# A change to a kernel

A Trainium2 kernel in raw Bass. Each change is traced through the code before it is run; then its result is given, and at the end why.

## The inputs

From the reference program:

~~~python
D_MODEL = 1024
BATCH = 1
SEQ = 256
DEPTH = 2
CHUNK = 64
N_MIXERS = 2
POOL_WINDOWS = (2, 4, 8, 16)
N_POOL_GROUPS = len(POOL_WINDOWS)
POOL_GROUP_DIM = D_MODEL // N_POOL_GROUPS
HEAD_DIM = 64
N_HEADS = D_MODEL // HEAD_DIM
Q_BLOCK = 128
D_FF_DENSE = ((8 * D_MODEL // 3 + 127) // 128) * 128
N_EXPERTS = 8
TOP_K = 2
D_FF_EXPERT = 7 * D_MODEL // 2
RMS_EPS = 1e-6
N_POOL_LAYERS = (DEPTH + 1) // 2
N_ATTN_LAYERS = DEPTH // 2
N_DENSE_LAYERS = (DEPTH + 1) // 2
N_MOE_LAYERS = DEPTH // 2
NEG_INF = -1e30
kernel_name = "hybrid_pool_fox_moe_trunk"
_drawn_inputs = setup_inputs
def setup_inputs(seed: int = 0) -> dict:
    key = jax.random.key(seed)
    ks = jax.random.split(key, 16)
    D, H = D_MODEL, N_HEADS
    def nrm(k, shape, fan_in):
        return jax.random.normal(k, shape, jnp.float32) * (fan_in ** -0.5)
    x = jax.random.normal(ks[0], (BATCH, SEQ, D), jnp.float32)
    norm_g = 1.0 + 0.05 * jax.random.normal(ks[1], (DEPTH, 4, D), jnp.float32)
    pool_w = nrm(ks[2], (N_POOL_LAYERS, N_POOL_GROUPS, POOL_GROUP_DIM, POOL_GROUP_DIM), POOL_GROUP_DIM)
    pool_scale = 1.0 + 0.1 * jax.random.normal(ks[3], (N_POOL_LAYERS, D), jnp.float32)
    attn_w_in = nrm(ks[4], (N_ATTN_LAYERS, D, 3 * D + H), D)
    attn_b_f = 3.0 + 0.5 * jax.random.normal(ks[5], (N_ATTN_LAYERS, H), jnp.float32)
    attn_w_out = nrm(ks[6], (N_ATTN_LAYERS, D, D), D)
    ffn_w_gate = nrm(ks[7], (N_DENSE_LAYERS, D, D_FF_DENSE), D)
    ffn_w_up = nrm(ks[8], (N_DENSE_LAYERS, D, D_FF_DENSE), D)
    ffn_w_down = nrm(ks[9], (N_DENSE_LAYERS, D_FF_DENSE, D), D_FF_DENSE)
    moe_w_router = nrm(ks[10], (N_MOE_LAYERS, D, N_EXPERTS), D)
    moe_w_gate = nrm(ks[11], (N_MOE_LAYERS, N_EXPERTS, D, D_FF_EXPERT), D)
    moe_w_up = nrm(ks[12], (N_MOE_LAYERS, N_EXPERTS, D, D_FF_EXPERT), D)
    moe_w_down = nrm(ks[13], (N_MOE_LAYERS, N_EXPERTS, D_FF_EXPERT, D), D_FF_EXPERT)
    return {"x": x, "norm_g": norm_g, "pool_w": pool_w, "pool_scale": pool_scale,
            "attn_w_in": attn_w_in, "attn_b_f": attn_b_f, "attn_w_out": attn_w_out,
            "ffn_w_gate": ffn_w_gate, "ffn_w_up": ffn_w_up, "ffn_w_down": ffn_w_down,
            "moe_w_router": moe_w_router, "moe_w_gate": moe_w_gate,
            "moe_w_up": moe_w_up, "moe_w_down": moe_w_down}
def setup_inputs(seed=0):
    import zlib
    import numpy as np
    out = dict(_drawn_inputs(seed))
    spreads = {}
    factors = {}
    for name, (base, spread) in spreads.items():
        noise = np.random.default_rng([zlib.crc32(name.encode()), seed]).standard_normal(out[name].shape)
        drawn = base * np.exp(spread * noise) if base else spread * noise
        out[name] = __import__('jax').numpy.asarray(drawn.astype(out[name].dtype))
    for name, factor in factors.items():
        out[name] = (out[name] * factor).astype(out[name].dtype)
    return out
~~~

## The kernel

This version passes the check below. Parts that the changes do not touch are left out, as marked.

~~~python
from contextlib import ExitStack
import numpy as np
import concourse.bass as bass
from concourse import mybir
P = 128
D = 1024
KB = D // P
T = 256
TB = T // P
HALF = 512
POOL_WINDOWS = (2, 4, 8, 16)
POOL_G = len(POOL_WINDOWS)
H = 16
HD = D // H
F_DENSE = 2816
FG = 256
N_FG = F_DENSE // FG
E = 8
# ... lines 19 to 25 left out
FFN_U0 = 1
V_U0 = FFN_U0 + 3 * N_FG
QK_U0 = V_U0 + 4
OUT_U0 = QK_U0 + H // 2
MOE_U0 = OUT_U0 + 4
ROUND_UNITS = 6 * N_EG
SELECT_STEPS = 11
X_ROUNDS = 3
C_IDENT = 0
C_TRI = 128
# ... lines 36 to 39 left out
C_ALL = 1024
# ... lines 41 to 44 left out
    for tb in range(TB):
        for i, to in enumerate((sel, sel2)):
# ... lines 47 to 49 left out
    for tb in range(TB):
# ... lines 51 to 57 left out
    for tb in range(TB):
# ... lines 59 to 66 left out
def trunk(nc, x_d, norm_g, pool_w, pool_scale, w_in, b_f, w_out, ffn_gate, ffn_up, ffn_down,
# ... lines 68 to 75 left out
    with ExitStack() as ctx:
        def sb(name, shape, dt=f32):
            return ctx.enter_context(nc.sbuf_tensor(name, shape, dt))
        def sem(name):
            return ctx.enter_context(nc.semaphore(name))
# ... lines 81 to 84 left out
        xn = sb("xn", [P, TB, D])
        h_hi = sb("h_hi", [P, KB, T], f32r)
        h_lo = sb("h_lo", [P, KB, T], f32r)
        with nc.sbuf_tensor("o_hi", [P, KB, T], f32r) as o_hi:
            pass
        y = sb("y", [P, TB, D])
        gain = sb("gain", [P, 2, D])
        consts = sb("consts", [P, C_ALL])
        sums = sb("sums", [P, 8, TB, 2])
        root_t = sb("root_t", [P, 5, TB])
        rstd = sb("rstd", [P, 8, TB])
        silu = sb("silu", [P, HALF])
        act = sb("act", [P, HALF])
        aT_hi = sb("aT_hi", [P, HALF], f32r)
        aT_lo = sb("aT_lo", [P, HALF], f32r)
# ... lines 100 to 107 stand in the diff
                return attn.enter_context(nc.sbuf_tensor(name, shape, dt))
            head_row = sa("head_row", [H, H, P])
            v = sa("v", [P, TB, D])
            qk = sa("qk", [P, 2 * T])
# ... lines 112 to 121 stand in the diff
            den = sa("den", [P, H // 2, 4])
            rden = sa("rden", [P, H // 2, 4])
        ye = sb("ye", [P, D])
        sel = sb("sel", [P, TB, P])
# ... lines 126 to 131 stand in the diff
        topf = sb("topf", [P, TB, 2])
        gate = sb("gate", [P, TB, 2])
        gtmp = sb("gtmp", [P, TB, 3])
# ... lines 135 to 145 left out
        bank = [ctx.enter_context(nc.psum_tensor(f"bank{i}", [P, HALF], f32)) for i in range(8)]
        ident = consts[:, C_IDENT:C_IDENT + P]
# ... lines 148 to 150 left out
        unit_used = sem("unit_used")
# ... lines 152 to 154 left out
        heads_in = sem("heads_in")
        small_in = sem("small_in")
        gain_first = [sem("gain_first0"), sem("gain_first1")]
        gain_in = [sem("gain_in0"), sem("gain_in1")]
        out_in = sem("out_in")
        sq_done = sem("sq_done")
        dve = sem("dve")
        xn_done = sem("xn_done")
        tr_done = sem("tr_done")
        h_hi_done = sem("h_hi_done")
# ... lines 165 to 170 stand in the diff
        aT_psum = sem("aT_psum")
        aT_hi_done = sem("aT_hi_done")
        aT_lo_done = sem("aT_lo_done")
        small_hi = sem("small_hi")
        small_lo = sem("small_lo")
        f_psum = sem("f_psum")
# ... lines 177 to 184 stand in the diff
        k_done = sem("k_done")
        s_psum = sem("s_psum")
        mx_done = sem("mx_done")
        exp_done = sem("exp_done")
        p_done = sem("p_done")
        pT_psum = sem("pT_psum")
        pT_done = sem("pT_done")
# ... lines 192 to 197 stand in the diff
        m_done = sem("m_done")
        rank_psum = sem("rank_psum")
        rtab_done = sem("rtab_done")
# ... lines 201 to 209 left out
        acc_done = sem("acc_done")
# ... lines 211 to 220 left out
        def u_gate(g):
            return FFN_U0 + (0 if g == 0 else 3 * g - 1 + 0)
        def u_up(g):
            return u_gate(g) + 1
        def u_down(g):
            return FFN_U0 + (3 * g + 4 if g < N_FG - 1 else 3 * g + 2)
        def j_gate(g):
            return 0 if g == 0 else 6 * g - 2
        def j_up(g):
# ... lines 230 to 235 stand in the diff
            if phase == 0:
                return t[:, 2 * b:2 * b + 2, :]
            return t[:, 4 * (b % 2):4 * (b % 2) + 4, (b // 2) * P:(b // 2 + 1) * P]
# ... lines 239 to 242 left out
        def _(sp):
            def rows(w, first, blocks, col, n):
                return w[first * P:(first + blocks) * P, col:col + n].rearrange("(b p) n -> p b n", p=P)
            def load(u, src, n):
                if u >= RAW_SLOTS:
                    sp.wait_ge(lo_ready, u - RAW_SLOTS + 1)
                sp.dma_start(part(raw, u % RAW_SLOTS, n), src).then_inc(raw_in[u % RAW_SLOTS], 16)
            for tb in range(TB):
                sp.dma_start(x[:, tb, :], x_d[0, tb * P:(tb + 1) * P, :]).then_inc(x_in[tb], 16)
# ... lines 252 to 260 stand in the diff
                    elif u == u_up(g):
                        load(u, rows(ffn_up[0], 0, KB, g * FG, FG), FG)
                    elif u == u_down(g):
# ... lines 264 to 295 left out
            rounds = sp.value_load(rtab_i[0:1, 0:1], min_val=E, max_val=E + X_ROUNDS)
# ... lines 297 to 305 left out
        def _(sc):
            def split_hi(slot, raw_slot, arrived, used):
                sc.wait_ge(raw_in[raw_slot], arrived)
                if used is not None:
                    sc.wait_ge(unit_used, used)
                nc.scalar.activation(w_hi[:, slot, :], raw[:, raw_slot, :], ACT.Copy).then_inc(hi_ready, 1)
            def hi(u):
# ... lines 313 to 328 stand in the diff
            for tb in range(TB):
                sc.wait_ge(x_in[tb], 16)
                squares(0, tb)
            hi(0)
# ... lines 333 to 343 stand in the diff
            def silu_group(q, used):
                sc.wait_ge(unit_used, used)
                if q is not None:
                    sc.wait_ge(act_done, q)
                nc.scalar.activation(silu[:, :], bank[0][:, :], ACT.Silu).then_inc(silu_done, 1)
            def aT_high(q):
                sc.wait_ge(aT_psum, q)
# ... lines 351 to 354 left out
            for g in range(N_FG):
                if g < N_FG - 1:
# ... lines 357 to 359 left out
                    if g > 0:
                        sc.wait_ge(unit_used, u_down(g - 1) + 1)
                    aT_high(g + 1)
                    hi(u_down(g) + 1)
                else:
                    hi(V_U0)
# ... lines 366 to 383 stand in the diff
                sc.wait_ge(unit_used, V_U0 + 2 * half + 2)
                for tb in range(TB):
                    nc.scalar.activation(v[:, tb, half * HALF:(half + 1) * HALF], bank[4 + 2 * half + tb][:, :],
                                         ACT.Copy).then_inc(v_done, 1)
# ... lines 388 to 398 left out
            for j in range(H // 2):
# ... lines 400 to 407 left out
                for i in range(2):
                    for b in range(TB):
                        sc.wait_ge(mx_done, 2 * j + i + 1)
                        nc.scalar.activation(logit[:, i, b * P:(2 * b + 1) * P], logit[:, i, b * P:(2 * b + 1) * P],
                                             ACT.Exp, bias=nmx[:, j, 2 * i + b:2 * i + b + 1],
                                             accum_out=den[:, j, 2 * i + b:2 * i + b + 1]).then_inc(exp_done, 1)
            pT_copy(H // 2 - 1)
# ... lines 415 to 427 stand in the diff
                sc.wait_ge(he_psum, r1)
                for i in range(2):
                    nc.scalar.activation(h_hi[:, 4 * i:4 * i + 4, 0:P], bank_blocks(3, 6 + i),
                                         ACT.Copy).then_inc(he_hi_done, 1)
            he_hi(1)
            sc.wait_ge(rtab_done, 1)
            rounds = sc.value_load(rtab_i[0:1, 0:1], min_val=E, max_val=E + X_ROUNDS)
            with sc.Fori(0, rounds) as r:
# ... lines 436 to 444 left out
                for g in range(N_EG):
# ... lines 446 to 457 left out
                    else:
                        hi_e(j_down(g))
                        hi_e(j_down(g) + 1)
                        sc.wait_ge(unit_used, used(j_down(g - 1) + 1))
# ... lines 462 to 464 left out
                he_hi(r + 2)
                sc.wait_ge(unit_used, used(ROUND_UNITS - 1))
                nc.scalar.activation(ye[:, 0:HALF], bank[4][:, :], ACT.Copy).then_inc(ye_act, 1)
# ... lines 468 to 478 stand in the diff
            def link(ins):
                steps[0] += 1
                ins.then_inc(dve, 1)
                ve.wait_ge(dve, steps[0])
            def split_lo(slot, raw_slot, ready):
                ve.wait_ge(hi_ready, ready)
                nc.vector.tensor_tensor(w_lo[:, slot, :], raw[:, raw_slot, :], w_hi[:, slot, :].bitcast(f32),
# ... lines 486 to 554 stand in the diff
                                        ALU.subtract).then_inc(small_lo, 1)
            def gated(q, used):
                ve.wait_ge(silu_done, q)
                ve.wait_ge(unit_used, used)
                ve.wait_ge(aT_psum, q - 1) if not isinstance(q, int) or q > 1 else None
                nc.vector.tensor_tensor(act[:, :], silu[:, :], bank[1][:, :], ALU.mult).then_inc(act_done, 1)
            def aT_low(q):
                ve.wait_ge(aT_hi_done, q)
# ... lines 563 to 566 left out
            for g in range(N_FG):
                if g < N_FG - 1:
# ... lines 569 to 572 left out
                    gated(g + 2, u_up(g + 1) + 1)
                else:
# ... lines 575 to 594 stand in the diff
            def out_lo(j):
                ve.wait_ge(o_hi_done, j + 1)
                nc.vector.tensor_tensor(o_lo[:, j, :], bank[6][:, 0:T], o_hi[:, j, :].bitcast(f32),
                                        ALU.subtract).then_inc(o_lo_done, 1)
            for j in range(H // 2):
                lo(QK_U0 + j + 2)
                ve.wait_ge(q_done, j + 1)
# ... lines 602 to 606 left out
                for i in range(2):
# ... lines 608 to 616 left out
                    nc.vector.tensor_scalar(nmx[:, j, 2 * i:2 * i + 2], mx[:, j, 2 * i:2 * i + 2], -1.0, None,
                                            ALU.mult).then_inc(mx_done, 1)
                for i in range(2):
                    ve.wait_ge(exp_done, 4 * j + 2 * i + 2)
                    link(nc.vector.reciprocal(rden[:, j, 2 * i:2 * i + 2], den[:, j, 2 * i:2 * i + 2]))
                    for b in range(TB):
                        lt = logit[:, i, b * P:(2 * b + 1) * P]
                        step = nc.vector.tensor_scalar(lt, lt, rden[:, j, 2 * i + b:2 * i + b + 1], None, ALU.mult)
                    step.then_inc(p_done, 1)
# ... lines 626 to 645 stand in the diff
            for tb in range(TB):
                step = nc.vector.max_index(topi[:, tb, :], top[:, tb, :], lg[:, tb, :])
            link(step)
            link(nc.vector.tensor_copy(topf[:, :, :], topi[:, :, 0:2]))
            nc.vector.tensor_tensor(gtmp[:, :, 0:1], top[:, :, 1:2], top[:, :, 0:1], ALU.subtract).then_inc(gap_done, 1)
# ... lines 651 to 696 left out
            with ve.Fori(0, rounds) as r:
# ... lines 698 to 724 left out
                nc.vector.tensor_copy(ye[:, HALF:D], bank[5][:, :]).then_inc(ye_dve, 1)
                with ve.If(r < rounds - 1):
                    lo_e(ROUND_UNITS + 1)
                ve.wait_ge(sc_psum, r + 1)
                ve.wait_ge(acc_done, r * 4 + 2)
                for tb in range(TB):
                    for half in range(2):
                        cols = slice(half * HALF, (half + 1) * HALF)
# ... lines 733 to 739 stand in the diff
            def three(out, a_hi, a_lo, b_hi, b_lo, first, last):
                mm(out, a_hi, b_hi, start=first, stop=False)
                mm(out, a_hi, b_lo, start=False, stop=False)
                return mm(out, a_lo, b_hi, start=False, stop=last)
            def weights(u, n):
# ... lines 745 to 759 stand in the diff
            for k in range(KB):
                at = bank[k // 2]
# ... lines 762 to 768 left out
            hi, lo = weights(0, FG)
            for tb in range(TB):
                tok = slice(tb * P, (tb + 1) * P)
                for g in range(POOL_G):
                    to = bank[4 + 2 * tb + g // 2][:, (g % 2) * FG:(g % 2 + 1) * FG]
                    for i in range(2):
                        k = 2 * g + i
# ... lines 776 to 800 stand in the diff
                    pe.wait_ge(silu_done, g + 1)
                    ffn_in(u_gate(g + 1), bank[0])
# ... lines 803 to 806 left out
                hi, lo = weights(u_down(g), D)
                for tb in range(TB):
                    for half in range(2):
                        cols = slice(half * HALF, (half + 1) * HALF)
                        for f in range(2):
                            tok = slice(f * T + tb * P, f * T + (tb + 1) * P)
                            step = three(bank[4 + 2 * tb + half][:, :], aT_hi[:, tok], aT_lo[:, tok],
                                         hi[:, f, cols], lo[:, f, cols], g == 0 and f == 0, g == N_FG - 1 and f == 1)
# ... lines 815 to 844 stand in the diff
                for i in range(2):
                    pe.wait_ge(p_done, 2 * j + i + 1)
# ... lines 847 to 850 left out
                    nc.tensor.transpose(bank[4 + i][:, 2 * P:3 * P], logit[:, i, 2 * P:3 * P], ident).then_inc(pT_psum, 1)
                if j > 0:
                    pe.wait_ge(o_lo_done, j)
                for i in range(2):
                    pe.wait_ge(pT_done, 2 * j + i + 1)
                    c = (2 * j + i) * HD
                    to = bank[6][i * HD:(i + 1) * HD, :]
# ... lines 858 to 860 left out
            for j in range(H // 2):
                hi, lo = weights(QK_U0 + j, T)
# ... lines 863 to 866 left out
                for i in range(2):
                    for k in range(KB):
                        cols = slice(i * P, (i + 1) * P)
# ... lines 870 to 876 left out
                for i in range(2):
# ... lines 878 to 880 left out
                    for b in range(TB):
                        to = bank[1 + i][:, b * P:b * P + (b + 1) * P]
                        mm(to, qk[h0:h0 + HD, b * P:(b + 1) * P], qk[h0:h0 + HD, T:T + (b + 1) * P],
                           start=True, stop=False)
                        step = mm(to, head_row[:, 2 * j + i, :], ncT[:, 0:(b + 1) * P], start=False, stop=True)
                    step.then_inc(s_psum, 1)
# ... lines 887 to 914 stand in the diff
            mm(bank[5][:, 0:E], before, mboth[:, 0, :], start=True, stop=True)
            mm(bank[5][:, E:2 * E], ones, mboth[:, 0, :], start=True, stop=False)
            mm(bank[5][:, E:2 * E], before, mboth[:, 1, :], start=False, stop=True)
            mm(bank[5][:, 2 * E:3 * E], ones, mboth[:, 0, :], start=True, stop=False)
            mm(bank[5][:, 2 * E:3 * E], ones, mboth[:, 1, :], start=False, stop=True).then_inc(rank_psum, 1)
# ... lines 920 to 928 left out
            rounds = pe.value_load(rtab_i[0:1, 0:1], min_val=E, max_val=E + X_ROUNDS)
            with pe.Fori(0, rounds) as r:
# ... lines 931 to 934 left out
                def expert_in(j, to):
                    for i in range(2):
                        hi, lo = weights_e(j + i, HALF)
# ... lines 938 to 952 left out
                for g in range(N_EG):
# ... lines 954 to 965 left out
                    for i in range(2):
                        hi, lo = weights_e(j_down(g) + i, D)
                        for half in range(2):
                            cols = slice(half * HALF, (half + 1) * HALF)
# ... lines 970 to 979 left out
                for tb in range(TB):
                    for half in range(2):
                        step = mm(bank[4 + 2 * tb + half][:, :], gselT[:, tb * P:(tb + 1) * P],
                                  ye[:, half * HALF:(half + 1) * HALF], start=True, stop=True)
# ... lines 984 to 1004 stand in the diff
                po.wait_ge(gT_psum, r + 1)
                po.wait_ge(sel_done, r + 1)
# ... lines 1007 to 1010 left out
def _constants():
# ... lines 1012 to 1021 left out
    tok = np.arange(T)
    bands = np.zeros((P, POOL_G, 3 * P), np.float32)
# ... lines 1024 to 1044 left out
~~~

## The check

Each version is built for the chip and then run in the instruction-level simulator with its race detector on. The run must end, and the outputs must be finite and agree with the reference within bounds. A version can fail by a data race, a semaphore race, a deadlock, NaN or inf, wrong values, a read of memory that it has not written, or a refusal by the build. The simulator fills memory that was never written with NaN and refuses most reads of bytes that still belong to an earlier tile.

## Change 1, to the kernel above

~~~diff
--- before.py
+++ after.py
@@ -100,8 +100,9 @@
         small_w = sb("small_w", [P, KB, H + E])
         wf2 = sb("wf2", [P, KB, 2 * H], f32r)
         wr2 = sb("wr2", [P, KB, 2 * E], f32r)
-        bf = sb("bf", [P, H])
-        with nc.sbuf_tensor("bands", [P, POOL_G, 3 * P], f32) as bands:
+        bf = sb("bf", [H, 1])
+        with nc.sbuf_tensor("bands", [P, POOL_G, 3 * P], f32) as bands, \
+                nc.sbuf_tensor("scale", [P, D], f32) as scale:
             pass
         with ExitStack() as attn:
             def sa(name, shape, dt=f32):
@@ -112,10 +113,9 @@
             logit = sa("logit", [P, 2, 3 * P])
             pT = sa("pT", [P, 2, 3 * P])
             o_lo = sa("o_lo", [P, KB, T], f32r)
-            fz = sa("fz", [P, TB, H])
-            fe = sa("fe", [P, TB, H])
-            fl = sa("fl", [P, TB, H])
-            logf = sa("logf", [P, TB, H])
+            fz = sa("fz", [H, T])
+            fe = sa("fe", [H, T])
+            fl = sa("fl", [H, T])
             ncT = sa("ncT", [H, T])
             mx = sa("mx", [P, H // 2, 4])
             nmx = sa("nmx", [P, H // 2, 4])
@@ -126,6 +126,7 @@
         gsel = sb("gsel", [P, TB, P])
         gselT = sb("gselT", [P, T])
         sel2 = sb("sel2", [P, TB, P])
+        lgT = sb("lgT", [E, T])
         lg = sb("lg", [P, TB, E])
         top = sb("top", [P, TB, 8])
         topi = sb("topi", [P, TB, 8], u32)
@@ -165,6 +166,8 @@
         h_lo_done = sem("h_lo_done")
         y0_psum = sem("y0_psum")
         y_done = sem("y_done")
+        scale_in = sem("scale_in")
+        yg_done = sem("yg_done")
         x_done = sem("x_done")
         silu_done = sem("silu_done")
         act_done = sem("act_done")
@@ -177,8 +180,6 @@
         fz_done = sem("fz_done")
         fe_done = sem("fe_done")
         fl_done = sem("fl_done")
-        logf_done = sem("logf_done")
-        c_psum = sem("c_psum")
         ncT_done = sem("ncT_done")
         v_done = sem("v_done")
         q_done = sem("q_done")
@@ -192,6 +193,8 @@
         o_psum = sem("o_psum")
         o_hi_done = sem("o_hi_done")
         o_lo_done = sem("o_lo_done")
+        lgT_psum = sem("lgT_psum")
+        lgT_done = sem("lgT_done")
         lg_psum = sem("lg_psum")
         gap_done = sem("gap_done")
         gexp_done = sem("gexp_done")
@@ -230,6 +233,15 @@
             return j_gate(g) + 2
         def j_down(g):
             return 6 * g + 8 if g < N_EG - 1 else 6 * g + 4
+        def sq_at(n, tb):
+            if n == 0:
+                return tb + 1
+            if n == 7:
+                return 20 + 2 * tb + 2
+            before, pre = 2 + 6 * ((n - 1) // 2), n % 2 == 0
+            if n in (3, 4):
+                return before + (4 + tb + 1 if pre else 2 * tb + 2)
+            return before + 3 * tb + (3 if pre else 2)
         def part(t, s, n):
             return t[:, s, :].rearrange("p (b n) -> p b n", n=n)
         def input_part(t, phase, b):
@@ -252,9 +264,17 @@
             sp.dma_start(gain[:, 0, :], norm_g[0, 0:1, :].to_broadcast([P, D])).then_inc(gain_first[0], 16)
             sp.dma_start(bands[:, :, :], bands_d).then_inc(bands_in, 16)
             load(0, pool_w[0].rearrange("g (b p) n -> p (g b) n", p=P), FG)
-            sp.dma_start(gain[:, 1, :], pool_scale.to_broadcast([P, D])).then_inc(gain_first[1], 16)
+            sp.dma_start(scale[:, :], pool_scale.to_broadcast([P, D])).then_inc(scale_in, 16)
+            sp.dma_start(gain[:, 1, :], norm_g[0, 1:2, :].to_broadcast([P, D])).then_inc(gain_first[1], 16)
             sp.dma_start(consts[:, :], consts_d).then_inc(consts_in, 16)
-            for u in range(FFN_U0, V_U0):
+            load(1, rows(ffn_gate[0], 0, KB, 0, FG), FG)
+            load(2, rows(ffn_up[0], 0, KB, 0, FG), FG)
+            sp.dma_start(small_w[:, :, 0:H],
+                         w_in[0, :, 3 * D:3 * D + H].rearrange("(k p) n -> p k n", p=P)).then_inc(small_in, 16)
+            sp.dma_start(small_w[:, :, H:H + E],
+                         w_router[0].rearrange("(k p) n -> p k n", p=P)).then_inc(small_in, 16)
+            sp.dma_start(bf[:, :], b_f.rearrange("o h -> h o")).then_inc(small_in, 16)
+            for u in range(FFN_U0 + 2, V_U0):
                 for g in range(N_FG):
                     if u == u_gate(g):
                         load(u, rows(ffn_gate[0], 0, KB, g * FG, FG), FG)
@@ -313,16 +333,25 @@
                 split_hi(u % SPLIT_SLOTS, u % RAW_SLOTS, landed[u],
                          u - SPLIT_SLOTS + 1 if u >= SPLIT_SLOTS else None)
             def squares(n, tb):
+                if n:
+                    sc.wait_ge(x_done, n - 2 + tb + 1)
                 nc.scalar.activation(xn[:, tb, :], x[:, tb, :], ACT.Square,
                                      accum_out=sums[:, n, tb, 0:1]).then_inc(sq_done, 1)
-            def post_squares(n, source, ready):
-                for tb in range(TB):
-                    sc.wait_ge(*ready[tb])
-                    for half in range(2):
-                        nc.scalar.activation(xn[:, tb, half * HALF:(half + 1) * HALF], source(tb, half),
-                                             ACT.Square, accum_out=sums[:, n, tb, half:half + 1]).then_inc(sq_done, 1)
-            def input_hi(phase):
-                for b in range(4):
+            def post_squares(n, tb, source, ready, squared, after=None):
+                sc.wait_ge(*ready)
+                for half in range(2):
+                    if half == 1 and after is not None:
+                        sc.wait_ge(yg_done, after)
+                    nc.scalar.activation(squared(tb, half), source(tb, half), ACT.Square,
+                                         accum_out=sums[:, n, tb, half:half + 1]).then_inc(sq_done, 1)
+            def in_xn(tb, half):
+                return xn[:, tb, half * HALF:(half + 1) * HALF]
+            def in_bank(tb, half):
+                return bank[2 * tb + half][:, :]
+            def in_y(tb, half):
+                return y[:, tb, half * HALF:(half + 1) * HALF]
+            def input_hi(phase, blocks=range(TB)):
+                for b in [2 * tb + i for tb in blocks for i in range(2)]:
                     sc.wait_ge(tr_done, 4 * phase + b + 1)
                     nc.scalar.activation(input_part(h_hi, phase, b), bank_blocks(phase, b),
                                          ACT.Copy).then_inc(h_hi_done, 1)
@@ -333,11 +362,12 @@
             input_hi(0)
             hi(1)
             hi(2)
-            post_squares(1, lambda tb, half: y[:, tb, half * HALF:(half + 1) * HALF], ((y_done, 2), (y_done, 4)))
-            for tb in range(TB):
-                sc.wait_ge(x_done, tb + 1)
-                squares(2, tb)
-            input_hi(1)
+            post_squares(1, 0, in_y, (y_done, 2), in_bank)
+            squares(2, 0)
+            post_squares(1, 1, in_y, (y_done, 4), in_bank)
+            input_hi(1, [0])
+            squares(2, 1)
+            input_hi(1, [1])
             sc.wait_ge(small_in, 48)
             nc.scalar.activation(wf2[:, :, 0:H], small_w[:, :, 0:H], ACT.Copy).then_inc(small_hi, 1)
             nc.scalar.activation(wr2[:, :, 0:E], small_w[:, :, H:H + E], ACT.Copy).then_inc(small_hi, 1)
@@ -366,18 +396,19 @@
                     sc.wait_ge(unit_used, u_down(g - 1) + 1)
                     aT_high(g + 1)
                     hi(V_U0 + 1)
-            post_squares(3, lambda tb, half: bank[4 + 2 * tb + half][:, :], ((y0_psum, 2), (unit_used, V_U0)))
-            for tb in range(TB):
-                sc.wait_ge(x_done, 2 + tb + 1)
-                squares(4, tb)
-            input_hi(2)
+            def ffn_out(tb, half):
+                return bank[4 + 2 * tb + half][:, :]
+            post_squares(3, 0, ffn_out, (y0_psum, 2), in_xn, after=3)
+            post_squares(3, 1, ffn_out, (unit_used, V_U0), in_xn)
+            squares(4, 0)
+            input_hi(2, [0])
+            squares(4, 1)
+            input_hi(2, [1])
             hi(V_U0 + 2)
             sc.wait_ge(fz_done, 1)
-            nc.scalar.activation(fe[:, :, :], fe[:, :, :], ACT.Exp, scale=-1.0).then_inc(fe_done, 1)
+            nc.scalar.activation(fe[:, :], fe[:, :], ACT.Exp, scale=-1.0).then_inc(fe_done, 1)
             sc.wait_ge(fe_done, 1)
-            nc.scalar.activation(fl[:, :, :], fe[:, :, :], ACT.Ln, bias=1.0).then_inc(fl_done, 1)
-            sc.wait_ge(c_psum, 1)
-            nc.scalar.activation(ncT[:, :], bank[3][0:H, 0:T], ACT.Copy, scale=-1.0).then_inc(ncT_done, 1)
+            nc.scalar.activation(fl[:, :], fe[:, :], ACT.Ln, bias=1.0).then_inc(fl_done, 1)
             hi(V_U0 + 3)
             hi(QK_U0)
             for half in range(2):
@@ -415,13 +446,16 @@
             out_hi(H // 2 - 1)
             for i in range(2):
                 hi(OUT_U0 + 2 + i)
-            post_squares(5, lambda tb, half: bank[(1, 2, 3, 7)[2 * tb + half]][:, :], ((y0_psum, 3), (unit_used, MOE_U0)))
-            for tb in range(TB):
-                sc.wait_ge(x_done, 4 + tb + 1)
-                squares(6, tb)
-            input_hi(3)
-            hi(MOE_U0)
-            hi(MOE_U0 + 1)
+            def attn_out(tb, half):
+                return bank[(1, 2, 3, 7)[2 * tb + half]][:, :]
+            post_squares(5, 0, attn_out, (y0_psum, 3), in_xn, after=7)
+            squares(6, 0)
+            post_squares(5, 1, attn_out, (unit_used, MOE_U0), in_xn, after=9)
+            input_hi(3, [0])
+            squares(6, 1)
+            input_hi(3, [1])
+            for j in range(2):
+                hi(MOE_U0 + j)
             sc.wait_ge(gap_done, 1)
             nc.scalar.activation(gtmp[:, :, 1:2], gtmp[:, :, 0:1], ACT.Exp).then_inc(gexp_done, 1)
             def he_hi(r1):
@@ -468,11 +502,7 @@
                 with sc.If(r < rounds - 1):
                     hi_e(ROUND_UNITS + 1)
             for tb in range(TB):
-                sc.wait_ge(acc_done, rounds * 4 + 2 * tb)
-                for half in range(2):
-                    cols = slice(half * HALF, (half + 1) * HALF)
-                    nc.scalar.activation(xn[:, tb, cols], y[:, tb, cols], ACT.Square,
-                                         accum_out=sums[:, 7, tb, half:half + 1]).then_inc(sq_done, 1)
+                post_squares(7, tb, in_y, (acc_done, rounds * 4 + 2 * tb), in_bank)
         @block.vector
         def _(ve):
             steps = [0]
@@ -486,69 +516,98 @@
                                         ALU.subtract).then_inc(lo_ready, 1)
             def lo(u):
                 split_lo(u % SPLIT_SLOTS, u % RAW_SLOTS, u + 1)
-            def root(n, tb, before):
-                m, m4, r, t, p = (root_t[:, i, tb:tb + 1] for i in range(5))
-                total = sums[:, n, tb, 0:1]
+            def root(n, first, blocks=1):
+                m, m4, r, t, p = (root_t[:, i, first:first + blocks] for i in range(5))
+                total = sums[:, n, first:first + blocks, 0]
+                ve.wait_ge(sq_done, sq_at(n, first + blocks - 1))
                 if n % 2:
-                    ve.wait_ge(sq_done, before + 2 * tb + 2)
-                    link(nc.vector.tensor_tensor(total, total, sums[:, n, tb, 1:2], ALU.add))
-                else:
-                    ve.wait_ge(sq_done, before + tb + 1)
+                    link(nc.vector.tensor_tensor(total, total, sums[:, n, first:first + blocks, 1], ALU.add))
                 nc.vector.tensor_scalar(m4, total, 0.25 / D, 0.25 * EPS, ALU.mult, ALU.add)
                 link(nc.vector.tensor_scalar(m, total, 1.0 / D, EPS, ALU.mult, ALU.add))
                 link(nc.vector.tensor_scalar(r.bitcast(i32), m.bitcast(i32), -0.5, float(0x5F3759DF),
                                              ALU.mult, ALU.add))
-                link(nc.vector.scalar_tensor_tensor(t, r, m, r, ALU.mult, ALU.mult))
-                link(nc.vector.scalar_tensor_tensor(r, t, -3.0, r, ALU.add, ALU.mult))
-                link(nc.vector.scalar_tensor_tensor(t, r, m4, r, ALU.mult, ALU.mult))
+                for scaled, op in ((m, "newton"), (m4, None)):
+                    if blocks == 1:
+                        link(nc.vector.scalar_tensor_tensor(t, r, scaled, r, ALU.mult, ALU.mult))
+                    else:
+                        link(nc.vector.tensor_tensor(t, r, r, ALU.mult))
+                        link(nc.vector.tensor_tensor(t, t, scaled, ALU.mult))
+                    if op:
+                        link(nc.vector.scalar_tensor_tensor(r, t, -3.0, r, ALU.add, ALU.mult))
                 link(nc.vector.tensor_scalar(p, t, -3.0 / 16, 5.0 / 8, ALU.mult, ALU.add))
                 link(nc.vector.tensor_tensor(p, p, t, ALU.mult))
-                link(nc.vector.scalar_tensor_tensor(rstd[:, n, tb:tb + 1], p, -15.0 / 16, r, ALU.add, ALU.mult))
-            def gain_landed(i):
-                if i < 2:
-                    ve.wait_ge(gain_first[i], 16)
+                link(nc.vector.scalar_tensor_tensor(rstd[:, n, first:first + blocks], p, -15.0 / 16, r,
+                                                    ALU.add, ALU.mult))
+            def gain_landed(n):
+                if n < 2:
+                    ve.wait_ge(gain_first[n], 16)
                 else:
-                    ve.wait_ge(gain_in[i % 2], 16 * (i // 2))
-            def norm_x(n, i):
-                for tb in range(TB):
-                    root(n, tb, 3 * n)
-                    if tb == 0:
-                        gain_landed(i)
-                    nc.vector.scalar_tensor_tensor(xn[:, tb, :], x[:, tb, :], rstd[:, n, tb:tb + 1],
-                                                   gain[:, i % 2, :], ALU.mult, ALU.mult).then_inc(xn_done, 1)
-            def add_normed(n, source, i):
-                for tb in range(TB):
-                    root(n, tb, 3 * n - 1)
-                    if tb == 0:
-                        gain_landed(i)
-                    for half in range(2):
-                        cols = slice(half * HALF, (half + 1) * HALF)
-                        step = nc.vector.scalar_tensor_tensor(y[:, tb, cols], source(tb, half), rstd[:, n, tb:tb + 1],
-                                                              gain[:, i % 2, cols], ALU.mult, ALU.mult)
-                    link(step)
-                    nc.vector.tensor_tensor(x[:, tb, :], x[:, tb, :], y[:, tb, :], ALU.add).then_inc(x_done, 1)
-            def input_lo(phase):
-                for b in range(4):
+                    ve.wait_ge(gain_in[n % 2], 16 * (n // 2))
+            def norm_x(n, tb):
+                gain_landed(n)
+                nc.vector.scalar_tensor_tensor(xn[:, tb, :], x[:, tb, :], rstd[:, n, tb:tb + 1],
+                                               gain[:, n % 2, :], ALU.mult, ALU.mult).then_inc(xn_done, 1)
+            def add_normed(n, tb, scaled):
+                nc.vector.scalar_tensor_tensor(x[:, tb, :], scaled[:, tb, :], rstd[:, n, tb:tb + 1], x[:, tb, :],
+                                               ALU.mult, ALU.add).then_inc(x_done, 1)
+            def scale_bank(n, tb, to, source, ready, beside):
+                gain_landed(n)
+                if beside:
+                    ve.wait_ge(*ready)
+                else:
+                    ve.wait_ge(sq_done, sq_at(n, tb))
+                for half in (1, 0):
+                    cols = slice(half * HALF, (half + 1) * HALF)
+                    if beside and half == 0:
+                        ve.wait_ge(sq_done, sq_at(n, tb) - 1)
+                    nc.vector.tensor_tensor(to[:, tb, cols], source(tb, half), gain[:, n % 2, cols],
+                                            ALU.mult).then_inc(yg_done, 1)
+                yg[0] += 2
+            def scaled_ready():
+                ve.wait_ge(yg_done, yg[0])
+            yg = [0]
+            def input_lo(phase, blocks=range(TB)):
+                for b in [2 * tb + i for tb in blocks for i in range(2)]:
                     ve.wait_ge(h_hi_done, 4 * phase + b + 1)
                     nc.vector.tensor_tensor(input_part(h_lo, phase, b), bank_blocks(phase, b),
                                             input_part(h_hi, phase, b).bitcast(f32),
                                             ALU.subtract).then_inc(h_lo_done, 1)
+            root(0, 0)
             norm_x(0, 0)
+            root(0, 1)
+            norm_x(0, 1)
             lo(0)
             input_lo(0)
             lo(1)
             lo(2)
-            gain_landed(1)
-            for tb in range(TB):
+            def pooled(tb):
                 ve.wait_ge(*((y0_psum, 1), (unit_used, 1))[tb])
                 for half in range(2):
                     cols = slice(half * HALF, (half + 1) * HALF)
-                    nc.vector.tensor_tensor(y[:, tb, cols], bank[4 + 2 * tb + half][:, :], gain[:, 1, cols],
+                    nc.vector.tensor_tensor(y[:, tb, cols], bank[4 + 2 * tb + half][:, :], scale[:, cols],
                                             ALU.mult).then_inc(y_done, 1)
-            ve.wait_ge(y_done, 4)
-            add_normed(1, lambda tb, half: y[:, tb, half * HALF:(half + 1) * HALF], 2)
-            norm_x(2, 3)
-            input_lo(1)
+            def pooled_gain(tb):
+                ve.wait_ge(y_done, 2 * tb + 2)
+                nc.vector.tensor_tensor(xn[:, tb, :], y[:, tb, :], gain[:, 1, :], ALU.mult).then_inc(yg_done, 1)
+                yg[0] += 1
+            ve.wait_ge(scale_in, 16)
+            pooled(0)
+            gain_landed(1)
+            pooled_gain(0)
+            root(1, 0)
+            scaled_ready()
+            add_normed(1, 0, xn)
+            pooled(1)
+            root(2, 0)
+            norm_x(2, 0)
+            pooled_gain(1)
+            root(1, 1)
+            input_lo(1, [0])
+            scaled_ready()
+            add_normed(1, 1, xn)
+            root(2, 1)
+            norm_x(2, 1)
+            input_lo(1, [1])
             for i, (wide, at, n) in enumerate(((wf2, 0, H), (wr2, H, E))):
                 ve.wait_ge(small_hi, i + 1)
                 nc.vector.tensor_tensor(wide[:, :, n:2 * n], small_w[:, :, at:at + n], wide[:, :, 0:n].bitcast(f32),
@@ -575,20 +634,31 @@
                     lo(V_U0)
                     aT_low(g + 1)
                     lo(V_U0 + 1)
-            add_normed(3, lambda tb, half: bank[4 + 2 * tb + half][:, :], 4)
-            norm_x(4, 5)
-            input_lo(2)
+            def ffn_out(tb, half):
+                return bank[4 + 2 * tb + half][:, :]
+            scale_bank(3, 0, y, ffn_out, (y0_psum, 2), True)
+            root(3, 0)
+            scaled_ready()
+            add_normed(3, 0, y)
+            scale_bank(3, 1, y, ffn_out, None, False)
+            root(4, 0)
+            norm_x(4, 0)
+            root(3, 1)
+            input_lo(2, [0])
+            scaled_ready()
+            add_normed(3, 1, y)
+            root(4, 1)
+            norm_x(4, 1)
+            input_lo(2, [1])
             ve.wait_ge(small_in, 48)
             ve.wait_ge(f_psum, 1)
-            for tb in range(TB):
-                link(nc.vector.tensor_tensor(fz[:, tb, :], bank[6][:, tb * 2 * H:tb * 2 * H + H], bf[:, :], ALU.add))
-                link(nc.vector.tensor_tensor(fz[:, tb, :], bank[6][:, tb * 2 * H + H:(tb + 1) * 2 * H],
-                                             fz[:, tb, :], ALU.add))
-            nc.vector.scalar_tensor_tensor(fe[:, :, :], fz[:, :, :], -1.0, fz[:, :, :], ALU.mult, ALU.max).then_inc(fz_done, 1)
+            link(nc.vector.tensor_scalar(fz[:, :], bank[2][0:H, 0:T], bf[:, 0:1], None, ALU.add))
+            nc.vector.scalar_tensor_tensor(fe[:, :], fz[:, :], -1.0, fz[:, :], ALU.mult, ALU.max).then_inc(fz_done, 1)
+            link(nc.vector.tensor_scalar(fz[:, :], fz[:, :], -1.0, 0.0, ALU.mult, ALU.max))
             lo(V_U0 + 2)
             ve.wait_ge(fl_done, 1)
-            nc.vector.scalar_tensor_tensor(logf[:, :, :], fz[:, :, :], 0.0, fl[:, :, :], ALU.min,
-                                           ALU.subtract).then_inc(logf_done, 1)
+            link(nc.vector.tensor_tensor(fz[:, :], fz[:, :], fl[:, :], ALU.add))
+            nc.vector.tensor_tensor_scan(ncT[:, :], fz[:, :], fz[:, :], 0.0, ALU.add, ALU.bypass).then_inc(ncT_done, 1)
             lo(V_U0 + 3)
             lo(QK_U0)
             lo(QK_U0 + 1)
@@ -626,20 +696,33 @@
             out_lo(H // 2 - 1)
             for i in range(2):
                 lo(OUT_U0 + 2 + i)
-            add_normed(5, lambda tb, half: bank[(1, 2, 3, 7)[2 * tb + half]][:, :], 6)
-            norm_x(6, 7)
-            input_lo(3)
-            lo(MOE_U0)
-            lo(MOE_U0 + 1)
+            def attn_out(tb, half):
+                return bank[(1, 2, 3, 7)[2 * tb + half]][:, :]
+            scale_bank(5, 0, v, attn_out, (y0_psum, 3), True)
+            root(5, 0)
+            scaled_ready()
+            add_normed(5, 0, v)
+            root(6, 0)
+            norm_x(6, 0)
+            scale_bank(5, 1, v, attn_out, (unit_used, MOE_U0), True)
+            root(5, 1)
+            scaled_ready()
+            add_normed(5, 1, v)
+            input_lo(3, [0])
+            root(6, 1)
+            norm_x(6, 1)
+            input_lo(3, [1])
+            for j in range(2):
+                lo(MOE_U0 + j)
             iota = consts[:, C_IOTA:C_IOTA + P]
             iota8 = consts[:, C_IOTA:C_IOTA + E]
             big, more, incl, shift, base = (ctab[:, i, :] for i in range(1, 6))
             nc.vector.memset(slots_step[:, :, :], float(P))
             link(nc.vector.tensor_scalar(base, iota8, float(P), None, ALU.mult))
+            ve.wait_ge(lgT_psum, 1)
+            nc.vector.tensor_copy(lgT[:, :], bank[4][0:E, 0:T]).then_inc(lgT_done, 1)
             ve.wait_ge(lg_psum, 1)
-            lg_ps = bank[4][:, 0:TB * 2 * E].rearrange("p (b i e) -> p b i e", b=TB, i=2)
-            link(nc.vector.tensor_copy(lg[:, :, :], lg_ps[:, :, 0, :]))
-            link(nc.vector.tensor_tensor(lg[:, :, :], lg_ps[:, :, 1, :], lg[:, :, :], ALU.add))
+            link(nc.vector.tensor_copy(lg[:, :, :], bank[5][:, 0:TB * E].rearrange("p (b e) -> p b e", e=E)))
             for tb in range(TB):
                 step = nc.vector.max(top[:, tb, :], lg[:, tb, :])
             link(step)
@@ -733,7 +816,14 @@
                         nc.vector.tensor_tensor(y[:, tb, cols], y[:, tb, cols], bank[4 + 2 * tb + half][:, :],
                                                 ALU.add).then_inc(acc_done, 1)
             ve.wait_ge(acc_done, rounds * 4 + 2)
-            add_normed(7, lambda tb, half: y[:, tb, half * HALF:(half + 1) * HALF], 8)
+            gain_landed(7)
+            for tb in range(TB):
+                nc.vector.tensor_tensor(xn[:, tb, :], y[:, tb, :], gain[:, 1, :], ALU.mult).then_inc(yg_done, 1)
+                yg[0] += 1
+            root(7, 0, TB)
+            scaled_ready()
+            for tb in range(TB):
+                add_normed(7, tb, xn)
         @block.tensor
         def _(pe):
             mm = nc.tensor.matmul
@@ -745,15 +835,19 @@
                 s = u % SPLIT_SLOTS
                 pe.wait_ge(lo_ready, u + 1)
                 return part(w_hi, s, n), part(w_lo, s, n)
-            def input_transposed(phase):
-                for tb in range(TB):
-                    pe.wait_ge(xn_done, 2 * phase + tb + 1)
-                    for i in range(2):
-                        for k in range(4):
-                            c = (4 * i + k) * P
-                            step = nc.tensor.transpose(bank[2 * tb + i][:, k * P:(k + 1) * P], xn[:, tb, c:c + P],
-                                                       ident)
-                        step.then_inc(tr_done, 1)
+            def input_transposed(phase, tb):
+                pe.wait_ge(xn_done, 2 * phase + tb + 1)
+                for i in range(2):
+                    for k in range(4):
+                        c = (4 * i + k) * P
+                        step = nc.tensor.transpose(bank[2 * tb + i][:, k * P:(k + 1) * P], xn[:, tb, c:c + P],
+                                                   ident)
+                    step.then_inc(tr_done, 1)
+            def three_t(to, wide, n):
+                for k in range(KB):
+                    step = three(to, wide[:, k, 0:n], wide[:, k, n:2 * n], h_hi[:, k, :], h_lo[:, k, :],
+                                 k == 0, k == KB - 1)
+                return step
             pe.wait_ge(bands_in, 16)
             for tb in range(TB):
                 pe.wait_ge(xn_done, tb + 1)
@@ -776,25 +870,26 @@
                         step = three(to, h_hi[:, k, tok], h_lo[:, k, tok], hi[:, k, :], lo[:, k, :], i == 0, i == 1)
                 step.then_inc((y0_psum, unit_used)[tb], 1)
             pe.wait_ge(consts_in, 16)
-            input_transposed(1)
-            def ffn_in(u, to):
+            def ffn_in(u, to, blocks=range(TB)):
                 hi, lo = weights(u, FG)
-                for tb in range(TB):
+                for tb in blocks:
                     tok = slice(tb * P, (tb + 1) * P)
-                    if u == u_gate(0):
-                        pe.wait_ge(h_lo_done, 4 + 2 * tb + 2)
                     for k in range(KB):
                         step = three(to[:, tb * FG:(tb + 1) * FG], h_hi[:, k, tok], h_lo[:, k, tok],
                                      hi[:, k, :], lo[:, k, :], k == 0, k == KB - 1)
-                step.then_inc(unit_used, 1)
+                if TB - 1 in blocks:
+                    step.then_inc(unit_used, 1)
             def transpose_act(q, sources):
                 pe.wait_ge(act_done, q)
                 pe.wait_ge(aT_lo_done, q - 1) if not isinstance(q, int) or q > 1 else None
                 for i, source in enumerate(sources):
                     step = nc.tensor.transpose(bank[2][:, i * P:(i + 1) * P], source, ident)
                 step.then_inc(aT_psum, 1)
-            ffn_in(u_gate(0), bank[0])
-            ffn_in(u_up(0), bank[1])
+            for tb in range(TB):
+                input_transposed(1, tb)
+                pe.wait_ge(h_lo_done, 4 + 2 * tb + 2)
+                ffn_in(u_gate(0), bank[0], [tb])
+                ffn_in(u_up(0), bank[1], [tb])
             pe.wait_ge(x_done, 2)
             for g in range(N_FG):
                 if g < N_FG - 1:
@@ -815,30 +910,23 @@
                     if g == N_FG - 1 and tb == 0:
                         step.then_inc(y0_psum, 1)
                 step.then_inc(unit_used, 1)
-            input_transposed(2)
-            pe.wait_ge(h_lo_done, 3 * 4)
-            pe.wait_ge(small_lo, 2)
-            for tb in range(TB):
-                tok = slice(tb * P, (tb + 1) * P)
-                for k in range(KB):
-                    mm(bank[6][:, tb * 2 * H:(tb + 1) * 2 * H], h_hi[:, k, tok], wf2[:, k, :], start=(k == 0), stop=False)
-                    step = mm(bank[6][:, tb * 2 * H:(tb + 1) * 2 * H], h_lo[:, k, tok], wf2[:, k, :],
-                              start=False, stop=(k == KB - 1))
-            step.then_inc(f_psum, 1)
-            def v_unit(i):
+            def v_unit(i, blocks=range(TB)):
                 hi, lo = weights(V_U0 + i, HALF)
-                for tb in range(TB):
+                for tb in blocks:
                     tok = slice(tb * P, (tb + 1) * P)
                     for k in range(4):
                         kb = 4 * (i % 2) + k
                         step = three(bank[4 + 2 * (i // 2) + tb][:, :], h_hi[:, kb, tok], h_lo[:, kb, tok],
                                      hi[:, k, :], lo[:, k, :], kb == 0, kb == KB - 1)
-                step.then_inc(unit_used, 1)
-            v_unit(0)
-            v_unit(1)
-            pe.wait_ge(logf_done, 1)
-            mm(bank[3][0:H, 0:T], logf[:, 0, :], consts[:, C_TRI:C_TRI + T], start=True, stop=False)
-            mm(bank[3][0:H, P:T], logf[:, 1, :], consts[:, C_TRI:C_TRI + P], start=False, stop=True).then_inc(c_psum, 1)
+                if TB - 1 in blocks:
+                    step.then_inc(unit_used, 1)
+            for tb in range(TB):
+                input_transposed(2, tb)
+                pe.wait_ge(h_lo_done, 2 * 4 + 2 * tb + 2)
+                v_unit(0, [tb])
+                v_unit(1, [tb])
+            pe.wait_ge(small_lo, 2)
+            three_t(bank[2][0:H, 0:T], wf2, H).then_inc(f_psum, 1)
             v_unit(2)
             v_unit(3)
             def head_outputs(j):
@@ -887,28 +975,26 @@
             head_outputs(H // 2 - 1)
             pe.wait_ge(o_lo_done, H // 2)
             pe.wait_ge(mx_done, H)
-            for w in range(4):
+            for w, tb in ((0, 0), (0, 1), (1, 0), (2, 0), (3, 0), (1, 1), (2, 1), (3, 1)):
                 hi, lo = weights(OUT_U0 + w, D)
-                for tb in range(TB):
-                    tok = slice(tb * P, (tb + 1) * P)
-                    for half in range(2):
-                        cols = slice(half * HALF, (half + 1) * HALF)
-                        for i in range(2):
-                            k = 2 * w + i
-                            step = three(bank[(1, 2, 3, 7)[2 * tb + half]][:, :], o_hi[:, k, tok], o_lo[:, k, tok],
-                                         hi[:, i, cols], lo[:, i, cols], k == 0, k == KB - 1)
-                    if w == 3 and tb == 0:
-                        step.then_inc(y0_psum, 1)
-                step.then_inc(unit_used, 1)
-            pe.wait_ge(x_done, 6)
-            input_transposed(3)
+                tok = slice(tb * P, (tb + 1) * P)
+                for half in range(2):
+                    cols = slice(half * HALF, (half + 1) * HALF)
+                    for i in range(2):
+                        k = 2 * w + i
+                        step = three(bank[(1, 2, 3, 7)[2 * tb + half]][:, :], o_hi[:, k, tok], o_lo[:, k, tok],
+                                     hi[:, i, cols], lo[:, i, cols], k == 0, k == KB - 1)
+                if w == 3 and tb == 0:
+                    step.then_inc(y0_psum, 1)
+                if tb == 1:
+                    step.then_inc(unit_used, 1)
+            for tb in range(TB):
+                input_transposed(3, tb)
             pe.wait_ge(h_lo_done, 4 * 4)
-            for tb in range(TB):
-                tok = slice(tb * P, (tb + 1) * P)
-                for k in range(KB):
-                    mm(bank[4][:, tb * 2 * E:(tb + 1) * 2 * E], h_hi[:, k, tok], wr2[:, k, :], start=(k == 0), stop=False)
-                    step = mm(bank[4][:, tb * 2 * E:(tb + 1) * 2 * E], h_lo[:, k, tok], wr2[:, k, :],
-                              start=False, stop=(k == KB - 1))
+            three_t(bank[4][0:E, 0:T], wr2, E).then_inc(lgT_psum, 1)
+            pe.wait_ge(lgT_done, 1)
+            for tb in range(TB):
+                step = nc.tensor.transpose(bank[5][:, tb * E:(tb + 1) * E], lgT[:, tb * P:(tb + 1) * P], ident[0:E, 0:E])
             step.then_inc(lg_psum, 1)
             pe.wait_ge(m_done, 1)
             ones, before = consts[:, C_ONES:C_ONES + P], consts[:, C_TRIS:C_TRIS + P]
@@ -984,21 +1070,14 @@
                 step.then_inc(sc_psum, 1)
         @block.gpsimd
         def _(po):
-            gains = [None, None] + [norm_g[n // 4, n % 4:n % 4 + 1, :] for n in range(1, 8)]
-            free = {2: (xn_done, 2), 3: (y_done, 4), 4: (x_done, 2), 5: (xn_done, 4), 6: (x_done, 4),
-                    7: (xn_done, 6), 8: (x_done, 6)}
-            def load_gain(i):
-                po.dma_start(gain[:, i % 2, :], gains[i].to_broadcast([P, D])).then_inc(gain_in[i % 2], 16)
-            po.dma_start(small_w[:, :, 0:H],
-                         w_in[0, :, 3 * D:3 * D + H].rearrange("(k p) n -> p k n", p=P)).then_inc(small_in, 16)
-            po.dma_start(small_w[:, :, H:H + E],
-                         w_router[0].rearrange("(k p) n -> p k n", p=P)).then_inc(small_in, 16)
-            po.dma_start(bf[:, :], b_f.to_broadcast([P, H])).then_inc(small_in, 16)
-            po.wait_ge(tr_done, 4)
-            po.dma_start(head_row[:, :, :], heads_d).then_inc(heads_in, 16)
-            for i in range(2, 9):
-                po.wait_ge(*free[i])
-                load_gain(i)
+            free = {2: (xn_done, 2), 3: (x_done, 2), 4: (xn_done, 4), 5: (x_done, 4), 6: (xn_done, 6), 7: (x_done, 6)}
+            for n in range(2, 8):
+                po.wait_ge(*free[n])
+                po.dma_start(gain[:, n % 2, :],
+                             norm_g[n // 4, n % 4:n % 4 + 1, :].to_broadcast([P, D])).then_inc(gain_in[n % 2], 16)
+                if n == 2:
+                    po.wait_ge(y_done, 4)
+                    po.dma_start(head_row[:, :, :], heads_d).then_inc(heads_in, 16)
             po.wait_ge(rtab_done, 1)
             rounds = po.value_load(rtab_i[0:1, 0:1], min_val=E, max_val=E + X_ROUNDS)
             with po.Fori(0, rounds) as r:
~~~

### Trace

1. Hunks in order.
 - Allocation: `bf` becomes [H,1]. `scale` is allocated beside `bands` and released. `fz`, `fe`, `fl` become [H,T], `logf` goes, and `lgT` [E,T] is new.
 - Semaphores: adds `scale_in`, `yg_done`, `lgT_psum`, `lgT_done`; drops `logf_done`, `c_psum`.
 - `sq_at` replaces the hand-passed counts.
 - SP: `scale` and gain 1 are loaded, units 1 and 2 hoisted, the small loads moved from the pool queue.
 - ScalarE: `post_squares` per token block, junk squares into `xn` or banks 0-3, `input_hi` per block.
 - VectorE: `root` over one or two blocks, `scale_bank`, `pooled_gain`, one-instruction `add_normed`, a scan for the forget gate, the `lgT` copy.
 - TensorE: per-block input, FFN and V work, `three_t`, reordered output units, router transposes in bank 5.
 - Pool: new `free` table, `head_row` load after `y_done` 4.

2. Does `sq_at` match ScalarE's order? Increments: squares(0) 1,2; post(1,0) 3,4; squares(2,0) 5; post(1,1) 6,7; squares(2,1) 8; post(3,0) 9,10; post(3,1) 11,12; squares(4) 13,14; post(5,0) 15,16; squares(6,0) 17; post(5,1) 18,19; squares(6,1) 20; post(7) 22,24. The function gives n=1: 4,7; n=2: 5,8; n=3: 8+2tb+2 = 10,12; n=4: 13,14; n=5: 16,19; n=6: 17,20; n=7: 22,24. All agree.

3. Can both engines read one bank in `scale_bank` with `beside`? The Trainium skill's PSUM page makes a same-bank, same-quadrant overlap an error even for two reads. `yg_done` counts: `pooled_gain` 1,2; (3,0) 3,4; (3,1) 5,6; (5,0) 7,8; (5,1) 9,10; final 11,12. VectorE reads half 1 first (bank 5) while ScalarE reads half 0 (bank 4). ScalarE's half 1 has `after=3`, the count of VectorE's half 1. VectorE's half 0 waits for `sq_at(3,0)-1` = 9, ScalarE's half 0. For n=5, 7 with 15 and 9 with 18 fit too. (3,1) waits for 12. The halves swap without meeting.

4. Do the junk squares in `in_bank` collide? post(1,0) writes banks 0,1 after `y_done` 2. That follows `y0_psum`, whose matmuls consume every phase-0 `h_lo` block, so VectorE's reads of banks 0-3 are over. TensorE's next write there needs `xn_done` 3, after `root(2,0)` waited for 5. Banks 2,3 by post(1,1) precede `xn_done` 4 the same way. The last use, post(7), waits for `rounds * 4` and `rounds * 4 + 2`, behind the final scatter matmuls. Ordered.

5. Is there a wait cycle at the first junction? VectorE: pooled(0), pooled_gain(0), root(1,0) at 4, x_done 1, pooled(1), root(2,0) at 5, xn_done 3, pooled_gain(1), root(1,1) at 7, `input_lo(1,[0])`. ScalarE: post(1,0), squares(2,0) on x_done 1, post(1,1) on y_done 4, input_hi on tr_done 5,6. TensorE transposes after xn_done 3. Pool loads gain 2 after xn_done 2, then waits for y_done 4, then x_done 2. Every wait points backwards. At the FFN exit ScalarE runs post(3,1) before squares(4,0), and VectorE's wait for 12 comes after x_done 3; no cycle.

6. Aliases. `bands` is 6144 bytes and `scale` 4096, so `scale` lies at 6144..10240 of the attention region, under `head_row` (0..8192) and `v` (8192..16384). Could `head_row` land on live `scale`? Pool waits for `y_done` 4, the last read of `scale`; `v` is written later still. After attention, `ye`, `sel`, `gsel`, `gselT`, `sel2` fill 0..8192 and `lgT` begins on `v`. `add_normed(5,1,v)` reads `v` before x_done 6, then squares(6,1) and `root(6,1)` at 20 precede the `lgT` copy. `y` sits on released `o_hi`; phase 5 now scales into `v`, so TensorE's remaining `o_hi` reads are untouched. `v` itself was last read by `head_outputs`, before `y0_psum` 3. No byte is taken early.

7. Gain buffers: slot 0 loads n=2,4,6 after xn_done 2,4,6; slot 1 loads n=3,5,7 after x_done 2,4,6, each behind `scaled_ready`. Waits are 16, 32, 48, and each next DMA follows the preceding wait. `small_in` still needs all three DMAs at 48.

8. TensorE blocks: tb 0 transposes into banks 0,1, then gate and up write 256 columns there after h_lo_done 6, when both readers are done; tb 1 uses banks 2,3 and then the other columns. The second `start` clears flags only, after tb 0's sums are complete. `unit_used` rises only with tb 1, gate before up. V accumulates in banks 4,5 after `ffn_out` was scaled. `three_t` writes bank 2 after h_lo_done 12.

9. Forget gate: `fe` = |z|, `fl` = ln(1+exp(-|z|)), `fz` = max(-z,0)+`fl` = -log sigmoid(z). The scan adds along the free dimension, giving the same `ncT` as the negated triangular product. The in-place `fz` rewrite follows its reader on VectorE with no wait between. `link` closes its read-after-write. Scores follow `lo(QK_U0)`, issued after the scan; the line that waits on `ncT_done` is left out.

10. Output units run (0,0),(0,1),(1,0),(2,0),(3,0),(1,1),(2,1),(3,1). At (3,0) only OUT_U0 is released, so `hi(OUT_U0+3)`, waiting for `unit_used` OUT_U0+4-SPLIT_SLOTS, needs three split slots. The constant is left out; two would deadlock. Releasing unit 0 first is exactly what three slots need, but that is inference. Accumulation banks 1,2 and 3,7 are distinct. `y0_psum` 3 comes at (3,0), `unit_used` MOE_U0 at (3,1).

11. Phase 3 lost `pe.wait_ge(x_done, 6)`. Transposes to banks 0,1 wait for xn_done 7, after (5,0)'s reads of 1 and 2; banks 2,3 wait for xn_done 8, after (5,1). Router: `lgT` is written by VectorE, `lgT_done` gates the [8,128] transposes with an 8×8 identity, `lg_psum` gates the copy, and `m_done` protects bank 5. The dropped lo·lo product is negligible.

12. `root(7,0,TB)` waits for 24; its [P,2] operands use tensor products instead of a scalar column. `xn` was last read by TensorE's `gather(r + 2)`, ahead of the scatter matmuls whose `sc_psum` VectorE waits for.

13. The counts, aliases and banks close. The riskiest new access is the shared reading of the output banks in `scale_bank`, closed by `sc.wait_ge(yg_done, after)` and `sq_at(n, tb) - 1`. The open point is the unseen slot count. The forecast is a pass.

Verdict before the run: it passes the check (chance of passing: 80 in 100).

### Result

The version passed the check.

## Why change 1 passed

A near version failed with a data race:

~~~text
RaceCondition: Single-core race (core 0)
WRITE(y) without proper synchronization with prior op READ(o_hi) which is PE instruction #2170, but this WRITE is only synchronized with PE instructions through #2168.
Prior Instruction I-5389 :  PE Matmult out=[dt.float32@bank3_set:[[512, 128], [1, 512]]] in=[dt.float32r@w_lo_set+4096:[[6144, 128], [1, 512]], dt.float32r@o_hi_set+640:[[2048, 128], [1, 128]]] start_tensor_calc=False stop_tensor_calc=False tile_size=(128, 128) tile_position=(0, 0) 
[cut]
~~~

From that version to this one:

~~~diff
--- before.py
+++ after.py
@@ -551,5 +551,5 @@
                 nc.vector.scalar_tensor_tensor(x[:, tb, :], scaled[:, tb, :], rstd[:, n, tb:tb + 1], x[:, tb, :],
                                                ALU.mult, ALU.add).then_inc(x_done, 1)
-            def scale_bank(n, tb, source, ready, beside):
+            def scale_bank(n, tb, to, source, ready, beside):
                 gain_landed(n)
                 if beside:
@@ -561,5 +561,5 @@
                     if beside and half == 0:
                         ve.wait_ge(sq_done, sq_at(n, tb) - 1)
-                    nc.vector.tensor_tensor(y[:, tb, cols], source(tb, half), gain[:, n % 2, cols],
+                    nc.vector.tensor_tensor(to[:, tb, cols], source(tb, half), gain[:, n % 2, cols],
                                             ALU.mult).then_inc(yg_done, 1)
                 yg[0] += 2
@@ -637,9 +637,9 @@
             def ffn_out(tb, half):
                 return bank[4 + 2 * tb + half][:, :]
-            scale_bank(3, 0, ffn_out, (y0_psum, 2), True)
+            scale_bank(3, 0, y, ffn_out, (y0_psum, 2), True)
             root(3, 0)
             scaled_ready()
             add_normed(3, 0, y)
-            scale_bank(3, 1, ffn_out, None, False)
+            scale_bank(3, 1, y, ffn_out, None, False)
             root(4, 0)
             norm_x(4, 0)
@@ -699,14 +699,14 @@
             def attn_out(tb, half):
                 return bank[(1, 2, 3, 7)[2 * tb + half]][:, :]
-            scale_bank(5, 0, attn_out, (y0_psum, 3), True)
+            scale_bank(5, 0, v, attn_out, (y0_psum, 3), True)
             root(5, 0)
             scaled_ready()
-            add_normed(5, 0, y)
+            add_normed(5, 0, v)
             root(6, 0)
             norm_x(6, 0)
-            scale_bank(5, 1, attn_out, (unit_used, MOE_U0), True)
+            scale_bank(5, 1, v, attn_out, (unit_used, MOE_U0), True)
             root(5, 1)
             scaled_ready()
-            add_normed(5, 1, y)
+            add_normed(5, 1, v)
             input_lo(3, [0])
             root(6, 1)
~~~

The easiest place to break was the scaled copy of the attention output. `y` is declared right after `with nc.sbuf_tensor("o_hi", ...)` is released, so the two share bytes. The reordered output loop raises `y0_psum` to 3 at `(3, 0)`, while units `(1, 1), (2, 1), (3, 1)` still read `o_hi` for token block 1. The only wait on TensorE in `scale_bank(5, 0, ...)` is `(y0_psum, 3)`, so its destination must not be `y`.

The line that keeps it right is `scale_bank(5, 0, v, attn_out, (y0_psum, 3), True)`, with `to[:, tb, cols]` as the destination. In the near version the write went to `y[:, tb, cols]`. The message says exactly that: a WRITE of `y` ordered with PE only through #2168, against a READ of `o_hi` by PE #2170, a matmul into `bank3`, which is token block 1, half 0. The writing instruction is not printed. Of the writes of `y` that the diff moves to `v`, only those of `scale_bank(5, 0, ...)` are not behind `(unit_used, MOE_U0)`, and the read at `o_hi_set+640` lies under its half 1, elements 512 to 1023 of `y`.

`v` is free by then: `head_outputs` precedes the output matmuls on TensorE, whose matmuls, the Trainium skill's TensorE page states, complete in program order. The rule that decides the case is the checker's, from the message: an engine's write over aliased bytes needs a wait that covers every earlier read by another engine.

On a chip. No chip run of this version is shown, and a pass in the simulator leaves that open.

The trace in hindsight. Step 6 decided it: "`y` sits on released `o_hi`; phase 5 now scales into `v`, so TensorE's remaining `o_hi` reads are untouched." The near run confirms that hazard. Step 13 ranked the shared bank reads riskiest instead; those closed too.



Steps 9 and 10 rested on left-out lines, the `ncT_done` wait and the value of `SPLIT_SLOTS`. The pass settles both for the simulator: no race on `ncT` and no deadlock from the slots. Step 6's byte offsets assume allocation in declaration order.

To carry over. When a reordered loop signals part of an output early, check the consumer's destination for aliases of operands that the remaining iterations still read. A released buffer's bytes may carry another name.
